# Two-layer transformer with attention, spatial gating and routed experts

A Trainium2 kernel in Tile, and a series of changes to it. Each change is traced through the code, then its result is given.

The kernel takes 512 tokens of width 1024 through an attention layer and a gated spatial layer, each followed by a mixture of 16 experts. In `moe` a loop over units gathers rows from `hdr`, transposes them, runs `gemm1`, `glu`, `to_hT` and `gemm2` on an expert's pieces and stores the result rows, except those of the last two units, in `ydr`; `gemm2` of one unit comes after `gemm1` of the next, with the `hh` tile of the earlier unit kept in `pend`. Tokens beyond the capacity planned for an expert are handled by `more()`, an `If` block on the number of overflow blocks, and `collect` and `combine` add the gated rows to the residual tiles `X`. SBUF and PSUM tiles come from tagged pools with a fixed number of slots, and weights are fetched ahead by a bounded number of pieces. The scheduler derives all semaphores and slot waits from the accesses of the tiles.

## The inputs

The reference program's inputs, by name, type and shape:

~~~text
x: float32 [1, 512, 1024]
c: float32 [1, 1024]
ctx: float32 [1, 256, 1024]
c_ctx: float32 [1024]
w_mod: float32 [2, 1024, 6144]
b_mod: float32 [2, 6144]
ln1_g: float32 [2, 1024]
ln1_b: float32 [2, 1024]
ln2_g: float32 [2, 1024]
ln2_b: float32 [2, 1024]
router_w: float32 [1024, 16]
router_bias: float32 [16]
moe_w1: float32 [2, 16, 1024, 512]
moe_w3: float32 [2, 16, 1024, 512]
moe_w2: float32 [2, 16, 512, 1024]
a_w_qkv: float32 [1, 1024, 1536]
a_w_o: float32 [1, 1024, 1024]
a_sink: float32 [1, 16]
b_w_in: float32 [1, 1024, 2048]
b_b_in: float32 [1, 2048]
b_ln_g: float32 [1, 1024]
b_ln_b: float32 [1, 1024]
b_w_s: float32 [1, 8, 128, 128]
b_b_s: float32 [1, 128, 8]
b_w_out: float32 [1, 1024, 1024]
c_w_in: float32 [0, 1024, 3072]
c_w_conv: float32 [0, 3, 1024]
c_w_out: float32 [0, 1024, 1024]
~~~

## The kernel

This version passes the check below. Parts that the changes do not touch are left out, as marked.

~~~python
import math
from contextlib import ExitStack, contextmanager
import concourse.bass as bass
import concourse.tile as tile
from concourse import mybir
from concourse._compat import with_exitstack
F32 = mybir.dt.float32
F32R = mybir.dt.float32r
BF = mybir.dt.bfloat16
I32 = mybir.dt.int32
AF = mybir.ActivationFunctionType
OP = mybir.AluOpType
AX = mybir.AxisListType
ALPHA = 4.0 ** 0.25
EPS = 1e-5
D = 1024
T = 512
NT = 4
E = 16
NEG = -1.0e30
OOB = 16384.0
NS, NP, NU = 28, 12, 8
LOOK = 25
VIS = ([(-1, 128), (-1, 128), (0, 128), (1, 128), (6, 64), (7, 64), (2, 128), (3, 128), (8, 64), (9, 64), (4, 128),
        (5, 128), (10, 64), (11, 64), (12, 64), (13, 64)],
       [(-1, 128), (-1, 128), (4, 64), (5, 64), (0, 320), (6, 64), (1, 256), (7, 64), (8, 64), (2, 192), (9, 64),
        (3, 128), (10, 64), (11, 64), (12, 64), (13, 64)])
NOV = 10
NR = E - 2
def units_of(l):
    r, row = [], NOV * 128
    for v, (_, cap) in enumerate(VIS[l]):
        for o in range(0, cap, 128):
            r.append((v, o, min(128, cap - o), row))
            row += r[-1][2]
    return r, row
UNITS = [units_of(l)[0] for l in range(2)]
ZR = [units_of(l)[1] - 128 for l in range(2)]
C_ID, C_COS, C_SIN, C_T16, C_PAIR, C_MISC, C_CAP, C_KEEP = 0, 128, 384, 640, 896, 912, 944, 1072
C_MP, C_MN, C_IOTA, C_TRI, C_SEL, C_SELX, C_END = 1072, 1200, 1328, 1456, 1584, 1712, 1840
def make_consts():
# ... lines 42 to 53 left out
    sgn = np.tile(np.concatenate([-np.ones(16), np.ones(16)]), 2)[None, :]
    a[:, C_COS:C_COS + 256] = cos.reshape(4, 128, 64).transpose(1, 0, 2).reshape(128, 256)
    a[:, C_SIN:C_SIN + 256] = (sin * sgn).reshape(4, 128, 64).transpose(1, 0, 2).reshape(128, 256)
    a[:, C_IOTA:C_IOTA + 128] = i[None, :]
    a[:, C_TRI:C_TRI + 128] = (i[:, None] < i[None, :])
    a[:, C_SEL:C_SEL + 128] = (i % 32 == 0)[:, None]
    a[:, C_SELX:C_SELX + 128] = (i % 32 == 16)[:, None]
    o = np.arange(16)
    a[:, C_T16:C_T16 + 256] = (o[None, :] <= o[:, None]).astype(np.float32).reshape(1, 256)
    j = np.arange(4)
    a[:, C_PAIR:C_PAIR + 16] = (j[None, :] < j[:, None]).astype(np.float32).reshape(1, 16)
    a[:, C_MISC] = i
    a[:, C_MISC + 1:C_MISC + 5] = j[None, :]
# ... lines 67 to 79 left out
def hybrid_kernel(ctx: ExitStack, tc: tile.TileContext, A, out):
    nc = tc.nc
    V, SC, PE, GP, SP = nc.vector, nc.scalar, nc.tensor, nc.gpsimd, nc.sync
    cst = ctx.enter_context(tc.tile_pool(name="cst", bufs=1))
    S = ctx.enter_context(tc.tile_pool(name="s", bufs=NS))
    XP = ctx.enter_context(tc.tile_pool(name="xp", bufs=6))
    sm = ctx.enter_context(tc.tile_pool(name="sm", bufs=1))
    ps = ctx.enter_context(tc.tile_pool(name="ps", bufs=2, space=bass.MemoryType.PSUM))
    dr = ctx.enter_context(tc.tile_pool(name="dr", bufs=1, space=bass.MemoryType.DRAM))
    pass
    uid = [0]
    def nid():
        uid[0] += 1
        return uid[0]
    def slot(shape, dt=F32, nm="s"):
        return S.tile(shape, dt, name=f"{nm}{nid()}", tag="s")
    def xslot(shape, dt=F32, nm="x"):
        return XP.tile(shape, dt, name=f"{nm}{nid()}", tag="x")
    def pslot():
        return PP[0].tile([128, 640], F32, name=f"P{nid()}", tag="P")
    def hslot(shape, dt=F32, nm="h"):
        return PP[0].tile(shape, dt, name=f"{nm}{nid()}", tag="h")
    def uslot(shape, dt=F32, nm="u"):
        return PP[0].tile(shape, dt, name=f"{nm}{nid()}", tag="u")
    def psA():
        return ps.tile([128, 1024], F32, name=f"pa{nid()}", tag="A", bufs=2)
    def psB():
        return ps.tile([128, 512], F32, name=f"pb{nid()}", tag="B", bufs=2)
    def psT(dt=F32):
        return ps.tile([128, 512], dt, name=f"pt{nid()}", tag="T", bufs=2)
    def small(shape, dt=F32, nm="m", bufs=2):
        return sm.tile(shape, dt, name=f"{nm}_{nid()}", tag=nm, bufs=bufs)
    def tt2(shape, dt=F32, nm="t"):
        return sm.tile(shape, dt, name=f"{nm}_{nid()}", tag="t2", bufs=9)
# ... lines 114 to 118 left out
    for j in range(48):
        pieces += [("mt", 1, j)]
        if 20 <= j < 20 + 2 * NOV and j % 2:
            pieces += [("zero", (j - 20) // 2)]
    pieces += [("wo", j) for j in range(8)]
    def moe_pieces(l):
        r, us = [], UNITS[l]
        def use(v, js):
            r.extend(p for p in [("moe", l, v, j) for j in js] if p not in r)
        for i, (v, o, n, row) in enumerate(us):
            use(v, range(8))
            if i:
                use(us[i - 1][0], range(8, 12))
            if i == 1:
                use(v, range(8, 12))
        use(us[-1][0], range(8, 12))
        return r
# ... lines 136 to 140 left out
    KSPLIT = ("qkv", "wo", "winv", "winu", "wout")
    raws, pairs, wdma = {}, {}, [None]
    issued, nsplit = [0], [0]
    LS, LR = [4], [8]
    limit = [pos["moe", 0, 2, 0]]
    regs = {}
    def issue(n):
# ... lines 148 to 168 left out
    def fetch(l, r, j, t):
        if (l, r) not in regs:
            regs[l, r] = nc.values_load(RT[l]["int"][0:1, r:r + 1], engines=[mybir.EngineType.SP], min_val=0,
                                        max_val=E - 1, skip_runtime_bounds_check_because=why)
        SP.dma_start(t, A["moe"][l, bass.ds(regs[l, r], 1), j].rearrange("a p n -> (a p) n"))
    def split(src):
        hi = slot([128, 1024], F32R, "wh")
        lo = slot([128, 1024], F32R, "wl")
        SC.copy(hi, src)
        V.tensor_sub(lo, src, hi.bitcast(F32))
        return hi, lo
    def ensure_split(n):
        while nsplit[0] < min(n, limit[0]):
            p = pieces[nsplit[0]]
            if p[0] not in KSPLIT:
                if p[0] == "zero":
                    issue(nsplit[0] + 1)
                elif nsplit[0] not in used:
                    return
            else:
                issue(nsplit[0] + 1)
                pairs[p] = split(raws[p])
            nsplit[0] += 1
    used = set()
    def raw(*p):
        i = pos[p]
        used.add(i)
        issue(i + 1)
        return raws[p]
    def hl(*p):
        ensure_split(pos[p] + 1)
        return pairs[p]
    def adv(*p):
        i = pos[p]
        issue(i + 1 + LR[0])
        ensure_split(i + 1 + LS[0])
        issue(i + 1 + LS[0] + LR[0])
    zero = cst.tile([128, 128], F32, name="zero")
    GP.memset(zero, 0.0)
    cols = cst.tile([128, 328], F32, name="cols")
# ... lines 209 to 217 left out
    cc = cst.tile([128, C_KEEP], F32, name="cc")
    SP.dma_start(cc, A["consts"][:, :C_KEEP])
    issue(10)
    sinkv = cst.tile([128, 16], F32, name="sinkv")
    SP.dma_start(sinkv, A["sink"].to_broadcast([128, 16]))
    rb = cst.tile([128, 16], F32, name="rb")
    SP.dma_start(rb, A["rbias"].to_broadcast([128, 16]))
    onesf = cst.tile([128, 128], F32, name="onesf")
    GP.memset(onesf, 1.0)
    idf = cc[:, C_ID:C_ID + 128]
    cs = cst.tile([128, 8, 32], F32, name="cs")
    SC.activation(cs[:, :, 0:16], cvec[:, 0:8, None].to_broadcast([128, 8, 16]), AF.Silu)
    SC.activation(cs[:, :, 16:32], cvec[:, 8:16, None].to_broadcast([128, 8, 16]), AF.Silu)
    sel2 = cst.tile([128, 2], F32R, name="sel2")
    V.tensor_copy(sel2[:, 0:1], ct[:, C_SEL - C_KEEP:C_SEL - C_KEEP + 1])
    V.tensor_copy(sel2[:, 1:2], ct[:, C_SELX - C_KEEP:C_SELX - C_KEEP + 1])
    idr = cst.tile([128, 128], F32R, name="idr")
    V.tensor_copy(idr, idf)
    idb = cst.tile([128, 128], BF, name="idb")
    V.tensor_copy(idb, idf)
    mk = cst.tile([128, 2, 128], BF, name="mk")
    V.tensor_copy(mk.rearrange("p a b -> p (a b)"), ct[:, C_MP - C_KEEP:C_MP - C_KEEP + 256])
    iotab = cst.tile([128, 128], BF, name="iotab")
    V.tensor_copy(iotab, ct[:, C_IOTA - C_KEEP:C_IOTA - C_KEEP + 128])
    trib = cst.tile([128, 128], BF, name="trib")
    V.tensor_copy(trib, ct[:, C_TRI - C_KEEP:C_TRI - C_KEEP + 128])
    onesb = cst.tile([128, 128], BF, name="onesb")
    V.memset(onesb, 1.0)
    selr = cst.tile([128, 128], F32R, name="selr")
    V.tensor_copy(selr, ct[:, C_SEL - C_KEEP:C_SEL - C_KEEP + 128])
    nsink = cst.tile([128, 16], F32, name="nsink")
    V.tensor_scalar(nsink, sinkv, -1.0, None, op0=OP.mult)
    aux = cst.tile([128, 4, 4], BF, name="aux")
# ... lines 251 to 254 left out
    mdr = dr.tile([8, D], F32, name="mdr")
    hdr = dr.tile([T, D], F32, name="hdr")
    ydr = dr.tile([max(ZR) + 1, D], F32, name="ydr")
    for z in ZR:
        SP.dma_start(ydr[z:z + 1, :].rearrange("o (a b) -> (o a) b", b=128), zero[0:8, :])
    mcol = cst.tile([128, 16, 2], F32, name="mcol")
    mv = [cst.tile([128, 48], F32, name=f"mv{l}") for l in range(2)]
# ... lines 262 to 311 left out
    def load_row(ap, nm="row", alloc=slot, q=SC):
        t = alloc([128, D], F32, nm)
        q.dma_start(t, ap.to_broadcast([128, D]))
        return t
# ... lines 316 to 322 left out
    def hsplit(src, hi, lo, k, col, n):
        g, b = mcol[:, 8 + k, col:col + 1], mcol[:, k, col:col + 1]
        tmp = tt2([128, 512], F32, "ht")[:, :n]
        V.tensor_scalar(tmp, src, g, b, op0=OP.mult, op1=OP.add)
        SC.activation(hi, src, AF.Identity, bias=b, scale=g)
        V.tensor_sub(lo, tmp, hi.bitcast(F32))
    cT, hT = {}, {}
    att = ExitStack()
    PP = [att.enter_context(tc.tile_pool(name="ph", bufs=8))]
# ... lines 332 to 347 left out
    def proj(p, h, i, w, c):
        r = slice(i * 128, (i + 1) * 128)
        for j in range(4):
            wh, wl = hl(w, 4 * c + j)
            for kk in range(2):
                k = 2 * j + kk
                hh, hlo = h[k]
                o = slice(kk * 512, kk * 512 + 512)
                PE.matmul(p, hh[:, r], wh[:, o], start=(k == 0), stop=False)
                PE.matmul(p, hh[:, r], wl[:, o], start=False, stop=False)
                PE.matmul(p, hlo[:, r], wh[:, o], start=False, stop=(k == 7))
# ... lines 359 to 379 left out
    def flush():
        while todo:
            todo.pop(0)()
# ... lines 383 to 414 left out
    def gem(n):
        for _ in range(n):
            if nmod[0] < 96:
                gemt(nmod[0] // 48, nmod[0] % 48)
                nmod[0] += 1
# ... lines 420 to 431 left out
        def tail():
            for s in range(2):
                pt = psT(F32R)
                for h in range(4):
                    PE.transpose(pt[:, h * 128:(h + 1) * 128], qbs[s][:, h].rearrange("p a d -> p (a d)"), idr)
                (SC.copy if s == 0 else V.tensor_copy)(qT[c, t][:, s * 4:s * 4 + 4, :],
                                                       pt.bitcast(F32).rearrange("p (g n) -> p g n", g=4))
# ... lines 439 to 445 left out
    OT = {}
    LR[0] = 6
    def att_unit(t, p, prev):
# ... lines 449 to 452 left out
        P = {}
# ... lines 454 to 499 left out
            def mm(i=i, kb=kb, tl=tl):
                for a in range(2):
                    g = 2 * p + a
                    PE.matmul(po[a * 64:(a + 1) * 64, :], Vt[kb // 3][:, kb % 3, g * 64:(g + 1) * 64], tl[:, a, :],
                              start=(i == 0), stop=(i == nb - 1), skip_group_check=True)
# ... lines 505 to 520 left out
    PP[0] = att.enter_context(tc.tile_pool(name="pp", bufs=NP))
# ... lines 522 to 531 left out
    PP[0] = ctx.enter_context(tc.tile_pool(name="pu", bufs=NU))
    def ln_stats(z, w):
        st = small([128, 2, 6], F32, w + "st")
        for i in range(2):
            V.bn_stats(st[:, i, :], z[:, i * 512:(i + 1) * 512])
        return ln_rstd(st, w)
    def ln_rstd(st, w):
        mv = small([128, 2], F32, w + "mv")
        V.bn_aggr(mv, st)
        v = small([128, 3], F32, w + "nv")
        V.tensor_scalar(v[:, 0:1], mv[:, 1:2], EPS, None, op0=OP.add)
        y = newton([v[:, i:i + 1] for i in range(3)], w)
        nmr = small([128, 1], F32, w + "nm")
        V.scalar_tensor_tensor(nmr, mv[:, 0:1], -1.0, y, op0=OP.mult, op1=OP.mult)
        return y, nmr
    @contextmanager
    def in_order(*engines):
        traced = nc.cur_bb.bb.instructions
        n = len(traced)
        yield
        before = {}
        for i in traced[n:]:
            for e in engines:
                if i.engine == e.engine:
                    if e in before:
                        tc.add_manual_dep(i, before[e].name, mybir.DependencyInfo(
                            mybir.DependencyClass.NoSync, mybir.DependencyReason.DATA), reason="order")
                    before[e] = i
    def last_norm(l, X, py, gf):
        R = RT[l]
# ... lines 562 to 568 left out
        def rows(t, u, y):
            for n in range(2):
                PE.matmul(o[t][n], R["oT"][n * 64:n * 64 + 64, u, t * 128:(t + 1) * 128], y[n * 64:n * 64 + 64, :],
                          start=(u == 0), stop=(u == 1))
        for t in range(4):
            rows(t, 0, R["yp"])
        def add(t, n):
            ns = slice(n * 512, n * 512 + 512)
            V.scalar_tensor_tensor(X[t][:, ns], o[t][n], 1.0, X[t][:, ns], op0=OP.mult, op1=OP.add,
                                   accum_out=s[:, t, n:n + 1])
        def mean(t):
            V.tensor_scalar(nmu[:, t:t + 1], s[:, t, 0:1], s[:, t, 1:2], -1.0 / D, op0=OP.add, op1=OP.mult)
            for n in range(2):
                j = tt2([128, 512], F32, "sq")
                SC.activation(j, X[t][:, n * 512:n * 512 + 512], AF.Square, bias=nmu[:, t:t + 1],
                              accum_out=q[:, t, n:n + 1])
        def var(t):
            w = v[t // 2][:, 0, t % 2:t % 2 + 1]
            V.tensor_scalar(w, q[:, t, 0:1], q[:, t, 1:2], 1.0 / D, op0=OP.add, op1=OP.mult)
            V.tensor_scalar(w, w, EPS, None, op0=OP.add)
        def norm(i):
            var(2 * i)
            var(2 * i + 1)
            y = newton([v[i][:, k] for k in range(3)], "x", 2)
            nmr = small([128, 2], F32, "xm")
            V.tensor_mul(nmr, nmu[:, 2 * i:2 * i + 2], y)
            return y, nmr
# ... lines 596 to 622 left out
    RT = {}
    NG = [ZR[l] // 128 + 1 - NOV for l in range(2)]
    def ln1_rows(l):
        ga = load_row(mdr[l * 4:l * 4 + 1, :], alloc=uslot)
        G = load_row(mdr[l * 4 + 2:l * 4 + 3, :], alloc=uslot)
        B = load_row(mdr[l * 4 + 1:l * 4 + 2, :], alloc=uslot)
# ... lines 629 to 634 left out
        SC.mul(g1, g1, ALPHA)
        SC.mul(b1, b1, ALPHA)
        gc = small([128, 8], F32, "gc", 1)
        bc = small([128, 8], F32, "bc", 1)
# ... lines 639 to 649 left out
        R = {}
# ... lines 651 to 659 left out
        RT[l] = R
        return ga, g1, b1, G, B
    def out_half(l, name, n, lh, x, ga, t, lg):
        p = psA()[:, 0:512]
        for j in range(4):
            wh, wl = hl(name, 4 * n + j)
            for i in range(2):
                c = j * 2 + i
                o = slice(i * 512, i * 512 + 512)
                PE.matmul(p, lh(t, c, 0), wh[:, o], start=(c == 0), stop=False)
                PE.matmul(p, lh(t, c, 0), wl[:, o], start=False, stop=False)
                PE.matmul(p, lh(t, c, 1), wh[:, o], start=False, stop=(c == 7))
        ns = slice(n * 512, n * 512 + 512)
        tmp = tt2([128, 512], F32, "oz")
        V.tensor_mul(tmp, p, ga[:, ns])
        V.scalar_tensor_tensor(x[:, ns], x[:, ns], ALPHA, tmp, op0=OP.mult, op1=OP.add)
        def logits():
            pt = psT()
            for k in range(4):
                PE.transpose(pt[:, k * 128:(k + 1) * 128], x[:, n * 512 + k * 128:n * 512 + (k + 1) * 128], idf)
            zt = tt2([128, 512], F32, "zt")
            SC.copy(zt, pt)
            for k in range(4):
                PE.matmul(lg[:, t * 16:(t + 1) * 16], zt[:, k * 128:(k + 1) * 128], RT[l]["rwg"][:, n * 4 + k, :],
                          start=(t + n + k == 0), stop=(n + k == 4), skip_group_check=True)
        return logits
    def route(l, s):
        R = RT[l]
# ... lines 688 to 691 left out
        def order(v, n, r, a, b):
            vj = v[:, :, None, :].to_broadcast([128, n, 4, 4])
            vi = v[:, :, :, None].to_broadcast([128, n, 4, 4])
            V.tensor_tensor(a, vj, vi, op=OP.is_equal)
            V.tensor_tensor(a, a, pair[:, None, :, :].to_broadcast([128, n, 4, 4]), op=OP.mult)
            V.tensor_tensor(b, vj, vi, op=OP.is_gt)
            V.tensor_add(a, a, b)
            V.tensor_reduce(r, a, axis=AX.X, op=OP.add)
# ... lines 700 to 720 left out
    def plan(l):
        R = RT[l]
        iota = cc[:, C_MISC + 8:C_MISC + 8 + NR]
        pp = psB()[:, :16]
        for t in range(4):
            PE.matmul(pp, onesb, R["sel"][:, t, :], start=(t == 0), stop=(t == 3))
        cu = small([128, NR], F32, "pcu", 1)
        V.scalar_tensor_tensor(cu, pp[:, 2:], 16.0, iota, op0=OP.mult, op1=OP.subtract)
        a = tt2([128, NR, NR], F32, "pa")
        V.tensor_tensor(a, cu[:, None, :].to_broadcast([128, NR, NR]), cu[:, :, None].to_broadcast([128, NR, NR]),
                        op=OP.is_gt)
        rk = small([128, NR], F32, "prk", 1)
        V.tensor_reduce(rk, a, axis=AX.X, op=OP.add)
        pm = R["pm"] = small([128, NR, NR], F32, "ppm", 1)
        V.tensor_tensor(pm, rk[:, None, :].to_broadcast([128, NR, NR]), iota[:, :, None].to_broadcast([128, NR, NR]),
                        op=OP.is_equal)
        q = tt2([128, NR, NR], F32, "pq")
        V.tensor_tensor(q, pm, cc[:, None, C_MISC + 10:C_MISC + 10 + NR].to_broadcast([128, NR, NR]), op=OP.mult)
        eb = small([128, NR], F32, "peb", 1)
        V.tensor_reduce(eb, q, axis=AX.X, op=OP.add)
        R["int"] = small([128, NR + 1], I32, "pint", 1)
        V.tensor_copy(R["int"][:, 0:NR], eb)
        con = cc[:, C_CAP + 64 * l:C_CAP + 64 * l + 32].rearrange("p (a e) -> p a e", a=2)
        cb = R["cb"] = small([128, 2, 16], F32, "pcb", 1)
        V.tensor_copy(cb[:, :, 0:2], con[:, :, 0:2])
        q = tt2([128, 2, NR, NR], F32, "pq")
        V.tensor_tensor(q, pm.rearrange("p r e -> p e r")[:, None].to_broadcast([128, 2, NR, NR]),
                        con[:, :, None, 2:].to_broadcast([128, 2, NR, NR]), op=OP.mult)
        V.tensor_reduce(cb[:, :, 2:], q, axis=AX.X, op=OP.add)
        ov = small([128, 16], F32, "pov", 1)
        V.tensor_tensor(ov, pp, cb[:, 0, :], op=OP.subtract)
        nb = R["nb"] = small([128, 16], F32, "pnb", 1)
        V.tensor_scalar(nb, ov, 0.5, None, op0=OP.is_gt)
        for lim in (128.5, 256.5):
            V.scalar_tensor_tensor(nb, ov, lim, nb, op0=OP.is_gt, op1=OP.add)
        no = small([128, 1], F32, "pno", 1)
        V.tensor_reduce(no, nb, axis=AX.X, op=OP.add)
        V.tensor_copy(R["int"][:, NR:], no)
        R["n"] = nc.values_load(R["int"][0:1, NR:], min_val=0, max_val=NOV, skip_runtime_bounds_check_because=why)
        def places():
            kr = R["kr"] = small([128, 4, 16], F32, "pkr", 1)
            V.tensor_copy(kr[:, :, 0:2], R["key"][:, :, 0:2])
            for i in range(2):
                ts = slice(2 * i, 2 * i + 2)
                q = tt2([128, 2, NR, NR], F32, "pq")
                V.tensor_tensor(q, R["key"][:, ts, None, 2:].to_broadcast([128, 2, NR, NR]),
                                pm[:, None].to_broadcast([128, 2, NR, NR]), op=OP.mult)
                V.tensor_reduce(kr[:, ts, 2:], q, axis=AX.X, op=OP.add)
        def rows():
            def al(x):
                return x[:, None, :].to_broadcast([128, 4, 16])
            cum = R["cum"] = small([128, 16], F32, "pcm", 1)
            q = tt2([128, 16, 16], F32, "pq")
            V.tensor_tensor(q, cc[:, C_T16:C_T16 + 256].rearrange("p (a b) -> p a b", a=16),
                            nb[:, None, :].to_broadcast([128, 16, 16]), op=OP.mult)
            V.tensor_reduce(cum, q, axis=AX.X, op=OP.add)
            dl = small([128, 16], F32, "pdl", 1)
            V.tensor_sub(dl, cum, nb)
            V.scalar_tensor_tensor(dl, dl, 128.0, cb[:, 0, :], op0=OP.mult, op1=OP.subtract)
            V.tensor_sub(dl, dl, cb[:, 1, :])
            m = small([128, 4, 16], F32, "pm", 1)
            V.tensor_tensor(m, R["key"], al(cb[:, 0, :]), op=OP.is_ge)
            V.tensor_tensor(m, m, al(dl), op=OP.mult)
            Q = small([128, 4, 16], F32, "pQ", 1)
            V.tensor_tensor(Q, R["key"], al(cb[:, 1, :]), op=OP.add)
            V.tensor_add(Q, Q, m)
            V.scalar_tensor_tensor(Q, Q, 4096.0, R["sel"], op0=OP.add, op1=OP.mult)
            ab = small([128, 2, 4], F32, "pab", 1)
            V.tensor_reduce(ab[:, 0, :], Q, axis=AX.X, op=OP.max)
            V.tensor_reduce(ab[:, 1, :], Q, axis=AX.X, op=OP.add)
            V.tensor_sub(ab[:, 1, :], ab[:, 1, :], ab[:, 0, :])
            is_a = R["isa"] = small([128, 4, 16], F32, "pia", 1)
            V.tensor_tensor(is_a, Q, ab[:, 0, :, None].to_broadcast([128, 4, 16]), op=OP.is_equal)
            V.tensor_scalar(ab, ab, -4096.0, None, op0=OP.add)
            mv_ = small([128, 2, 4], F32, "pmv", 1)
            V.tensor_scalar(mv_, ab, ZR[l] - 0.5, None, op0=OP.is_lt)
            V.scalar_tensor_tensor(mv_, ab, -float(ZR[l]), mv_, op0=OP.add, op1=OP.mult)
            R["row"] = small([128, 2, 4], I32, "prow", 1)
            V.tensor_scalar(R["row"], mv_, float(ZR[l]), None, op0=OP.add)
        def gates():
# ... lines 801 to 812 left out
            for u in range(2):
                q = tt2([128, 4, NR], F32, "pq")
                r = VIS[l][u - 2][0]
                V.tensor_tensor(q, g[:, :, 2:], pm[:, None, r, :].to_broadcast([128, 4, NR]), op=OP.mult)
                V.tensor_reduce(R["gl"][:, u, :], q, axis=AX.X, op=OP.add)
        return places, rows, gates
    def tokens(gi, hot, n):
        p = psB()
        for i in range(n):
            for t in range(4):
                oh = small([128, 128], BF, "oh", 6)
                hot(oh, i, t)
                PE.matmul(p[:, i * 4:i * 4 + 4], oh, aux[:, t, :], start=(i == 0 and t == 0), stop=(t == 3),
                          skip_group_check=True)
        r = small([128, NOV, 4], F32, "sr")[:, :n]
        V.tensor_copy(r.rearrange("p a b -> p (a b)"), p[:, :n * 4])
        ix = small([128, NOV], F32, "six")[:, :n]
        iv = small([128, NOV], F32, "siv")[:, :n]
        V.scalar_tensor_tensor(ix, r[:, :, 1], 128.0, r[:, :, 0], op0=OP.mult, op1=OP.add)
        V.tensor_scalar(iv, r[:, :, 2], -OOB, OOB, op0=OP.mult, op1=OP.add)
        V.tensor_add(gi, ix, iv)
    def slots(l, g0, g1):
        R = RT[l]
        def hot(oh, i, t):
            for v, o, n, row in UNITS[l]:
                c = row - (NOV + g0 + i) * 128
                if 0 <= c < 128:
                    k = R["key"][:, t, v:v + 1] if v < 2 else R["kr"][:, t, VIS[l][v][0] + 2:VIS[l][v][0] + 3]
                    V.tensor_scalar(oh[:, c:c + n], iotab[:, :n], k, -float(o), op0=OP.subtract, op1=OP.is_equal)
        tokens(R["gi"][:, g0:g1], hot, g1 - g0)
    last = [None]
    def gather(gi, xg=None):
        if xg is None:
            xg = uslot([128, D], F32, "xg")
        GP.memset(xg, 0.0)
        last[0] = GP.indirect_dma_start(out=xg, out_offset=None, in_=hdr,
                                        in_offset=bass.IndirectOffsetOnAxis(ap=gi, axis=0),
                                        bounds_check=T - 1, oob_is_err=False)
        return xg
    def to_xT(xg, xt=None):
        xt = xt or uslot([128, 8, 128], F32, "xt")
        for a in range(2):
            pt = psT()
            for k in range(4):
                c = (a * 4 + k) * 128
                PE.transpose(pt[:, k * 128:(k + 1) * 128], xg[:, c:c + 128], idf)
            (SC.copy if a else V.tensor_copy)(xt[:, a * 4:a * 4 + 4, :], pt.rearrange("p (k n) -> p k n", k=4))
        return xt
    def gemm1(n, xt, c, get, adv):
        p = psA() if n == 128 else psB()
        for k in range(8):
            w = get(k)
            for h in range(2):
                o = p[:, h * 512:h * 512 + 512] if n == 128 else p[h * 64:h * 64 + 64, :]
                PE.matmul(o.rearrange("p (m c) -> p m c", m=2), xt[:, k, c:c + n],
                          w.rearrange("p (m h c) -> p h m c", m=2, h=2)[:, h], start=(k == 0), stop=(k == 7),
                          skip_group_check=True)
            adv()
        return p
    def glu(n, p):
        m = n // 64
        s = tt2([128, m, 256], F32, "si")
        pv = p.rearrange("p (h c) -> p h c", h=m)
        SC.activation(s, pv[:, :, :256], AF.Silu)
        V.tensor_mul(s, s, pv[:, :, 256:])
        return s
    def to_hT(n, s):
        pt = psT()
        m = n // 32
        sv = s.rearrange("p h c -> p (h c)")
        for k in range(m):
            PE.transpose(pt[:, k * 128:(k + 1) * 128], sv[:, k * 128:(k + 1) * 128], idf)
        hh = tt2([128, m * 128], F32, "hh")
        SC.copy(hh, pt[:, :m * 128])
        if n == 128:
            return [hh[:, f * 128:(f + 1) * 128] for f in range(4)]
        return [hh[:, f % 2 * 128 + f // 2 * 64:f % 2 * 128 + f // 2 * 64 + 64] for f in range(4)]
    def gemm2(n, ht, get, adv):
        py = psA() if n == 128 else psB()
        for f in range(4):
            w = get(8 + f)
            for h in range(2):
                o = py[:, h * 512:h * 512 + 512] if n == 128 else py[h * 64:h * 64 + 64, :]
                PE.matmul(o, ht[f], w[:, h * 512:h * 512 + 512], start=(f == 0), stop=(f == 3), skip_group_check=True)
            adv()
        return py
    def store(n, row, py, gf, ys=None):
        ys = ys or uslot([128, n * 8], F32, "ys")
        V.tensor_mul(ys, py, gf[n])
        if n == 128:
            GP.dma_start(ydr[row:row + 128, :], ys)
        else:
            for h in range(2):
                GP.dma_start(ydr[row:row + 64, h * 512:h * 512 + 512], ys[h * 64:h * 64 + 64, :])
    def last_slots(l):
        R = RT[l]
# ... lines 909 to 924 left out
    def collect(l, a, alloc):
        R = RT[l]
        for t in range(4):
            R["y", t, a] = alloc([128, D], F32, "y")
            GP.indirect_dma_start(out=R["y", t, a], out_offset=None, in_=ydr[:ZR[l] + 1, :],
                                  in_offset=bass.IndirectOffsetOnAxis(ap=R["row"][:, a, t:t + 1], axis=0),
                                  bounds_check=ZR[l], oob_is_err=False)
    def combine(l, a, X):
        R = RT[l]
        for t in range(4):
            V.scalar_tensor_tensor(X[t], R["y", t, a], R["g"][:, a, t:t + 1], X[t], op0=OP.mult, op1=OP.add)
    def moe(l, rest, X):
        R = RT[l]
        gfr = mdr[l * 4 + 3:l * 4 + 4, :]
        gf = {128: load_row(gfr, alloc=xslot), 64: xslot([128, 512], F32, "gfh")}
        for h in range(2):
            SC.dma_start(gf[64][h * 64:h * 64 + 64, :], gfr[:, h * 512:h * 512 + 512].to_broadcast([64, 512]))
        xg = {}
        for g in range(2):
            slots(l, g, g + 1)
            xg[g] = gather(R["gi"][:, g:g + 1])
        places, rows, gates = plan(l)
        with tc.issue_after(last[0].ins):
            rest(0, 2)
        more(l, gf)
        first = pos["moe", l, 0, 0]
        limit[0] = len(pieces) if l else pos["winu", 0]
        done = [0]
        units = UNITS[l]
        n = len(units)
        xt = {0: to_xT(xg[0])}
        pend = None
        def stage(i):
            v = units[i][0]
            lastuse = i + 1 == n or units[i + 1][0] != v
            def adv():
                if lastuse:
                    done[0] += 1
                    issue(first + done[0] + LOOK)
            return lambda j: raw("moe", l, v, j), adv
        def fin():
            i, ht = pend
            py = gemm2(units[i][2], ht, *stage(i))
            if i < n - 2:
                store(units[i][2], units[i][3], py, gf)
            elif i == n - 2:
                R["yp"] = slot([128, 512], F32, "ys")
                V.scalar_tensor_tensor(R["yp"], py, R["gs"][:, 0:1], gf[64], op0=OP.mult, op1=OP.mult)
            return py
        for i, (v, o, m, row) in enumerate(units):
            g, c = row // 128 - NOV, row % 128
            p = gemm1(m, xt[g], c, *stage(i))
            s = glu(m, p)
            if i == 0:
                places()
                slots(l, 2, 4)
                rows()
            if c == 0 and g + 2 < NG[l]:
                xg[g + 2] = gather(R["gi"][:, g + 2:g + 3])
                if i == 0:
                    with tc.issue_after(last[0].ins):
                        rest(2, 4)
            if c + m == 128 and g + 1 < NG[l]:
                xt[g + 1] = to_xT(xg[g + 1])
                if i and g + 3 < NG[l]:
                    slots(l, g + 3, g + 4)
            if i == n // 2:
                gates()
            if i == n - 4:
                last_slots(l)
            if pend:
                fin()
            if i == n - 2:
                collect(l, 1, uslot)
                collect(l, 0, slot)
            if i == n - 1:
                combine(l, 1, X)
            pend = (i, to_hT(m, s))
        py = fin()
        combine(l, 0, X)
        limit[0] = len(pieces) if l else pos["moe", 1, 2, 0]
        return py, gf[64]
    def more(l, gf):
        R = RT[l]
        n, nb, cb = R["n"], R["nb"], R["cb"]
        ys = uslot([128, D], F32, "ys")
        xg = uslot([128, D], F32, "xg")
        xt = uslot([128, 8, 128], F32, "xt")
        pre = [slot([128, 1024], F32, "over") for _ in range(3)]
        e16 = cc[:, C_MISC + 8:C_MISC + 8 + NOV]
        cum, sh = small([128, 16], F32, "oc", 1), [128, NOV, 16]
        one, eo = small(sh, F32, "oo", 1), small([128, NOV], F32, "oe", 1)
        ko, off = small([128, 4, NOV], F32, "ok", 1), small([128, 16], F32, "of", 1)
        oi, oj = small([128, NOV], I32, "oi", 1), small([128, NOV], I32, "oj", 1)
        def lists():
            q = tt2([128, 16, 16], F32, "pq")
            V.tensor_tensor(q, cc[:, C_T16:C_T16 + 256].rearrange("p (a b) -> p a b", a=16),
                            nb[:, None, :].to_broadcast([128, 16, 16]), op=OP.mult)
            V.tensor_reduce(cum, q, axis=AX.X, op=OP.add)
            q = tt2(sh, F32, "pq")
            V.tensor_tensor(q, cum[:, None, :].to_broadcast(sh), e16[:, :, None].to_broadcast(sh), op=OP.is_le)
            V.tensor_reduce(eo, q, axis=AX.X, op=OP.add)
            V.tensor_scalar(eo, eo, 15.0, None, op0=OP.min)
            V.tensor_copy(oi, eo)
            V.tensor_tensor(one, eo[:, :, None].to_broadcast(sh),
                            cc[:, None, C_MISC + 8:C_MISC + 24].to_broadcast(sh), op=OP.is_equal)
            V.tensor_sub(off, cum, nb)
            V.scalar_tensor_tensor(off, off, -128.0, cb[:, 0, :], op0=OP.mult, op1=OP.add)
            q = tt2(sh, F32, "pq")
            V.tensor_tensor(q, one, off[:, None, :].to_broadcast(sh), op=OP.mult)
            V.tensor_reduce(eo, q, axis=AX.X, op=OP.add)
            V.scalar_tensor_tensor(eo, e16, 128.0, eo, op0=OP.mult, op1=OP.add)
            for t in range(4):
                q = tt2(sh, F32, "pq")
                V.tensor_tensor(q, one, R["key"][:, t, None, :].to_broadcast(sh), op=OP.mult)
                V.tensor_reduce(ko[:, t, :], q, axis=AX.X, op=OP.add)
            V.tensor_tensor(ko, ko, eo[:, None, :].to_broadcast([128, 4, NOV]), op=OP.subtract)
            def hot(oh, i, t):
                V.tensor_scalar(oh, iotab, ko[:, t, i:i + 1], None, op0=OP.is_equal)
            tokens(oj, hot, NOV)
        def block(i):
            gather(oj[:, i:i + 1], xg)
            e = nc.values_load(oi[0:1, i:i + 1], engines=[mybir.EngineType.SP], min_val=0, max_val=E - 1,
                               skip_runtime_bounds_check_because=why)
            src = A["moe"][l, bass.ds(e, 1)].rearrange("a j p n -> (a j) p n")
            def get(j):
                SP.dma_start(pre[j % 3], src[j])
                return pre[j % 3]
            to_xT(xg, xt)
            s = glu(128, gemm1(128, xt, 0, get, lambda: None))
            py = gemm2(128, to_hT(128, s), get, lambda: None)
            store(128, i * 128, py, gf, ys)
        with tc.If(n > 0):
            lists()
            block(0)
            for i in range(1, NOV):
                with tc.If(n > i):
                    block(i)
    def mix_out(l, name, X, lh):
        ga, g1, b1, G, B = ln1_rows(l)
        for j in range(8):
            hl(name, j)
# ... lines 1067 to 1070 left out
        for n in range(2):
            for t in range(4):
# ... lines 1073 to 1075 left out
                if n:
                    x = X[t]
                    rstd, nmr = ln_rstd(st[:, t], "a")
                    def sig(t=t, rstd=rstd, nmr=nmr):
                        R = RT[l]
                        u = small([128, 16], F32, "ru")
                        V.scalar_tensor_tensor(u, R["se"], nmr, R["be"], op0=OP.mult, op1=OP.add)
                        V.scalar_tensor_tensor(u, lg[:, t * 16:(t + 1) * 16], rstd, u, op0=OP.mult, op1=OP.add)
                        SC.activation(s[:, t, :], u, AF.Sigmoid)
                    sig()
                    SC.activation(x, x, AF.Identity, bias=nmr, scale=rstd)
                    def to_h(t=t, x=x):
                        h = uslot([128, D], F32, "h")
                        for ns in [slice(0, 1024)] if t < 3 else [slice(0, 512), slice(512, 1024)]:
                            V.tensor_mul(h[:, ns], x[:, ns], G[:, ns])
                            (V if t == 3 else GP).tensor_add(h[:, ns], h[:, ns], B[:, ns])
                        SC.dma_start(hdr[t * 128:(t + 1) * 128, :], h)
                    if t < 3:
                        to_h()
            adv(name, 4 * n + 3)
        issue(pos["moe", l, 2, 0])
        RT[l]["s"] = s
        route(l, s)
        to_h()
        def rest(t0, t1):
            for t in range(t0, t1):
                GP.tensor_mul(X[t], X[t], g1)
                GP.tensor_add(X[t], X[t], b1)
        return rest
    X0 = [xslot([128, D], F32, "x") for _ in range(4)]
    for t in range(4):
        SC.dma_start(X0[t], A["x"][t])
    rest = mix_out(0, "wo", X0, lambda t, c, s: OT[t, c // 4][:, s, (c % 4) * 128:(c % 4 + 1) * 128])
    py, gf = moe(0, rest, X0)
    binv = load_row(A["binv"], alloc=uslot)
    X = X0
    lg2 = load_row(A["ln2_g"][0:1, :], alloc=uslot)
    lb2 = load_row(A["ln2_b"][0:1, :], alloc=uslot)
    for j in range(4):
        hl("winv", j)
# ... lines 1116 to 1123 left out
    def pre(t):
        x = X[t]
        ts = slice(t * 128, (t + 1) * 128)
        for a in range(2):
            pt = psT()
# ... lines 1129 to 1139 left out
            for b in range(2):
# ... lines 1141 to 1143 left out
                f = V.tensor_sub(lo[:, :, ts], tv, hi[:, :, ts].bitcast(F32))
        GP.tensor_mul(x, x, lg2)
        GP.tensor_add(x, x, lb2)
        return f
    def vhalf(t, n):
        ns = slice(n * 512, n * 512 + 512)
        p = psB()
        proj(p, gk, t, "winv", n)
        v = vv[t][:, ns]
        V.tensor_add(v, p, binv[:, ns])
        SC.activation(v, v, AF.Gelu_apprx_tanh)
    def vnorm(t):
        v = vv[t]
        rstd, nmr = ln_stats(v, "c")
        SC.activation(v, v, AF.Identity, bias=nmr, scale=rstd)
    for t, (y, nmr) in zip((0, 2), last_norm(0, X, py, gf)):
        for i in range(2):
            SC.activation(X[t + i], X[t + i], AF.Identity, bias=nmr[:, i:i + 1], scale=y[:, i:i + 1])
    with in_order(V, SC):
        pre(0)
        pre(1)
# ... lines 1165 to 1183 left out
    for f in range(8):
        fs = slice(f * 128, f * 128 + 128)
        V.scalar_tensor_tensor(bs[:, fs], p[:, fs], gcol[:, 8 + f:9 + f], bsr[:, fs], op0=OP.mult, op1=OP.add)
    LS[0], LR[0] = 2, 4
    gated = []
    for f in range(8):
        wh, wl = hl("winu", f)
        p = psB()
        for k in range(8):
            ws = slice(k * 128, k * 128 + 128)
            PE.matmul(p, wh[:, ws], gk[k][0], start=(k == 0), stop=False)
            PE.matmul(p, wh[:, ws], gk[k][1], start=False, stop=False)
# ... lines 1196 to 1211 left out
        gated.append(gp)
    rest = mix_out(1, "wout", X, lambda t, c, s: gated[c][:, s, t * 128:(t + 1) * 128])
    py, gf = moe(1, rest, X)
    g2 = load_row(A["ln2_g"][1:2, :])
    b2 = load_row(A["ln2_b"][1:2, :])
    for t, (y, nmr) in zip((0, 2), last_norm(1, X, py, gf)):
        for i in range(2):
            x = X[t + i]
            SC.activation(x, x, AF.Identity, bias=nmr[:, i:i + 1], scale=y[:, i:i + 1])
            V.tensor_mul(x, x, g2)
            (GP if t == 0 else V).tensor_add(x, x, b2)
            SP.dma_start(out[0, (t + i) * 128:(t + i + 1) * 128, :], x)
def host_arrays(inputs):
# ... lines 1225 to 1227 left out
    c = np.ascontiguousarray
    r["x"] = c(g["x"][0].reshape(4, 128, D))
    r["xT"] = c(g["x"][0].T.reshape(4, 2, 128, T).transpose(0, 2, 1, 3).reshape(4, 128, 1024))
    r["cT"] = c(g["ctx"][0].T.reshape(2, 4, 128, 256).transpose(0, 2, 1, 3).reshape(2, 128, 1024))
    w = g["w_mod"].reshape(2, 2, 4, 128, 24, 256).transpose(0, 4, 1, 3, 2, 5)
    r["mod"] = c(w.reshape(2, 48, 128, 1024)[:1, :16])
    r["mt"] = c(g["w_mod"].transpose(0, 2, 1).reshape(2, 48, 128, 1024))
    r["crow"] = c(g["c"])
    ln = np.stack([g["ln1_g"], g["ln1_b"], g["ln2_g"], g["ln2_b"]], 1)
    r["cols"] = c(np.concatenate([
        g["c"][0].reshape(8, 128).T, g["c_ctx"].reshape(8, 128).T,
        g["b_mod"].reshape(96, 128).T,
        g["b_ln_g"][0].reshape(8, 128).T, g["b_ln_b"][0].reshape(8, 128).T, g["b_b_in"][0, :1024].reshape(8, 128).T,
        ln.reshape(64, 128).T, g["router_w"].reshape(8, 128, 16).transpose(1, 0, 2).reshape(128, 128)], 1))
    for n in ("ln1_g", "ln1_b", "ln2_g", "ln2_b"):
        r[n] = c(g[n])
    r["rbias"] = c(g["router_bias"].reshape(1, 16))
    r["sink"] = c(g["a_sink"].reshape(1, 16))
    w = g["a_w_qkv"][0].reshape(4, 2, 128, 3, 512)[:, :, :, [2, 0, 1]]
    r["qkv"] = c(w.transpose(3, 0, 2, 1, 4).reshape(12, 128, 1024))
    w = g["a_w_o"][0].reshape(2, 2, 4, 64, 1024).transpose(0, 2, 1, 3, 4).reshape(4, 2, 128, 2, 512)
    r["wo"] = c(w.transpose(3, 0, 2, 1, 4).reshape(8, 128, 1024))
    moe = np.empty((2, E, 12, 128, 1024), np.float32)
    moe[:, :, :8, :, :512] = g["moe_w1"].reshape(2, E, 8, 128, 512)
    moe[:, :, :8, :, 512:] = g["moe_w3"].reshape(2, E, 8, 128, 512)
    moe[:, :, 8:] = g["moe_w2"].reshape(2, E, 4, 128, 1024)
    r["moe"] = moe
    w = g["b_w_in"][0].reshape(8, 128, 2048)
    r["winu"] = c(w[:, :, :1024].reshape(8, 128, 8, 128).transpose(2, 1, 0, 3).reshape(8, 128, 1024))
    r["winv"] = c(w[:, :, 1024:].reshape(4, 2, 128, 2, 512).transpose(3, 0, 2, 1, 4).reshape(8, 128, 1024))
    r["binv"] = c(g["b_b_in"][:, 1024:])
    r["ws"] = c(g["b_w_s"][0].transpose(2, 0, 1).reshape(128, 1024))
    r["bs"] = c(g["b_b_s"][0].T.reshape(1, 1024))
    r["wout"] = c(g["b_w_out"][0].reshape(4, 2, 128, 2, 512).transpose(3, 0, 2, 1, 4).reshape(8, 128, 1024))
    r["consts"] = make_consts()
    return r
def kernel(**inputs):
    import concourse.bacc as _bacc
    from concourse.bass_utils import run_bass_kernel_spmd as _run
    nc = _bacc.Bacc("TRN2", target_bir_lowering=False, num_devices=1)
    arrays = host_arrays(inputs)
    A = {k: nc.dram_tensor("in_" + k, a.shape, mybir.dt.from_np(a.dtype), kind="ExternalInput").ap()
         for k, a in arrays.items()}
    out = nc.dram_tensor("out_x", (1, T, D), F32, kind="ExternalOutput").ap()
    with tile.TileContext(nc, schedule_with_timeline_sim=True) as tc:
        hybrid_kernel(tc, A, out)
    r = _run(nc, [{"in_" + k: a for k, a in arrays.items()}], core_ids=[0])
    return r.results[0]["out_x"]
~~~

## The check

Each version is built for the chip and then run in the instruction-level simulator with its race detector on. The run must end, and the outputs must be finite and agree with the reference within bounds. A version can fail by a data race (a PSUM bank conflict among them), a semaphore race, a deadlock, NaN or inf, wrong values, a read of memory that it has not written, or a refusal by the build. The simulator fills memory that was never written with NaN and refuses most reads of bytes that still belong to an earlier tile. Tile gives a tile its slot at its first write; tiles of one tag take their slots in the order in which the code first writes them, while other ready work may be reordered; a deadlock over slots is found when the kernel is built.

## Change 1, to the kernel above

~~~diff
--- before.py
+++ after.py
@@ -19,8 +19,8 @@
 E = 16
 NEG = -1.0e30
 OOB = 16384.0
-NS, NP, NU = 28, 12, 8
-LOOK = 25
+NS, NP, NU = 26, 12, 10
+LOOK = 22
 VIS = ([(-1, 128), (-1, 128), (0, 128), (1, 128), (6, 64), (7, 64), (2, 128), (3, 128), (8, 64), (9, 64), (4, 128),
         (5, 128), (10, 64), (11, 64), (12, 64), (13, 64)],
        [(-1, 128), (-1, 128), (4, 64), (5, 64), (0, 320), (6, 64), (1, 256), (7, 64), (8, 64), (2, 192), (9, 64),
@@ -756,7 +756,6 @@
         no = small([128, 1], F32, "pno", 1)
         V.tensor_reduce(no, nb, axis=AX.X, op=OP.add)
         V.tensor_copy(R["int"][:, NR:], no)
-        R["n"] = nc.values_load(R["int"][0:1, NR:], min_val=0, max_val=NOV, skip_runtime_bounds_check_because=why)
         def places():
             kr = R["kr"] = small([128, 4, 16], F32, "pkr", 1)
             V.tensor_copy(kr[:, :, 0:2], R["key"][:, :, 0:2])
@@ -944,9 +943,7 @@
             slots(l, g, g + 1)
             xg[g] = gather(R["gi"][:, g:g + 1])
         places, rows, gates = plan(l)
-        with tc.issue_after(last[0].ins):
-            rest(0, 2)
-        more(l, gf)
+        rest(0, 4)
         first = pos["moe", l, 0, 0]
         limit[0] = len(pieces) if l else pos["winu", 0]
         done = [0]
@@ -981,9 +978,6 @@
                 rows()
             if c == 0 and g + 2 < NG[l]:
                 xg[g + 2] = gather(R["gi"][:, g + 2:g + 3])
-                if i == 0:
-                    with tc.issue_after(last[0].ins):
-                        rest(2, 4)
             if c + m == 128 and g + 1 < NG[l]:
                 xt[g + 1] = to_xT(xg[g + 1])
                 if i and g + 3 < NG[l]:
@@ -1000,13 +994,16 @@
             if i == n - 1:
                 combine(l, 1, X)
             pend = (i, to_hT(m, s))
+            if i == 3:
+                more(l, gf)
         py = fin()
         combine(l, 0, X)
         limit[0] = len(pieces) if l else pos["moe", 1, 2, 0]
         return py, gf[64]
     def more(l, gf):
         R = RT[l]
-        n, nb, cb = R["n"], R["nb"], R["cb"]
+        nb, cb = R["nb"], R["cb"]
+        n = nc.values_load(R["int"][0:1, NR:], min_val=0, max_val=NOV, skip_runtime_bounds_check_because=why)
         ys = uslot([128, D], F32, "ys")
         xg = uslot([128, D], F32, "xg")
         xt = uslot([128, 8, 128], F32, "xt")
@@ -1099,8 +1096,8 @@
         to_h()
         def rest(t0, t1):
             for t in range(t0, t1):
-                GP.tensor_mul(X[t], X[t], g1)
-                GP.tensor_add(X[t], X[t], b1)
+                V.tensor_mul(X[t], X[t], g1)
+                V.tensor_add(X[t], X[t], b1)
         return rest
     X0 = [xslot([128, D], F32, "x") for _ in range(4)]
     for t in range(4):
~~~

The change resizes NS, NU and LOOK, moves more(), with its load of the count, to after unit 3, and runs rest(0, 4) on the vector engine in one go. Two things are to be checked: whether tags "s" and "u" have slots for pre, ys, xg and xt beside the tiles then live, and whether the hh tile in pend can keep its "t2" slot until fin() reads it.

The loop calls `issue(first + done[0] + LOOK)`, which runs 22 pieces ahead of those done. `pre` adds 3 tiles, and 25 fit in `NS` = 26; `g1` and `b1` are last read by `rest(0, 4)` before the loop. In "u", `xg[5]` and `xt[4]` are waiting for later units after unit 3, and `ys`, `xg` and `xt` of `more()` make five of 10. This place holds.

`pend = (i, to_hT(m, s))` leaves the `hh` of unit 3 live, because its reader is `gemm2` in the `fin()` of pass i = 4, behind `more(l, gf)`. An `If` is scheduled as one discrete unit. Its body writes 7 "t2" tiles in `lists()` and 2 in each of 10 `block` calls, 27 in all, so it needs all of `bufs=9`; `hh` leaves it 8.

Unit 3 of layer 0 has 128 rows, so that `gemm2` writes `py = psA()`. Tag "A" follows code order, and the `psA()` tiles of `block` come first. The block waits for `hh`, `hh` for `gemm2`, and `gemm2` for the block: a deadlock.

Verdict: it deadlocks.

Result: the version deadlocked.

~~~text
DeadlockException: Deadlock detected!
Tile pcb_1704_7596 (needed by I-7597, InstTensorCopy from kernel.py::745) is waiting for a slot of tag 'pcb' of pool 'sm' (bufs=1); all of that tag's slots are held by pcb_792_3498.
Tile row1676_7522 (needed by I-7523, InstDMACopy from kernel.py::314) is waiting for a slot of tag 'x' of pool 'xp' (bufs=6); all of that tag's slots are held by gfh765_3426, row764_3424, x639_2832, x640_2833, x641_2834, x642_2835.
Tile ohf_1291_5664 (needed by I-5665, InstTensorScalarPtr from kernel.py::916) is waiting for a slot of tag 'ohf' of pool 'sm' (bufs=2); all of that tag's slots are held by ohf_1289_5656, ohf_1290_5660.
[cut]
~~~

## Change 2, to the kernel above

~~~diff
--- before.py
+++ after.py
@@ -1099,8 +1099,8 @@
         to_h()
         def rest(t0, t1):
             for t in range(t0, t1):
-                GP.tensor_mul(X[t], X[t], g1)
-                GP.tensor_add(X[t], X[t], b1)
+                V.tensor_mul(X[t], X[t], g1)
+                V.tensor_add(X[t], X[t], b1)
         return rest
     X0 = [xslot([128, D], F32, "x") for _ in range(4)]
     for t in range(4):
~~~

The change moves the multiply by g1 and the addition of b1 in rest from the GPSIMD engine to the vector engine. Two things are to be checked: whether each X[t] update stays after the reads in to_h and before combine when issue_after names a gather on another engine, and whether the slots of g1 and b1 are released without a cycle of waits.

`to_h` reads `x` in `V.tensor_mul(h[:, ns], x[:, ns], G[:, ns])`, and `mix_out` calls it for all four tiles before it returns `rest`. `rest` rewrites `X[t]` in place, and `combine` reads `X[t]` from `i == n - 1` on. `issue_after` adds its edge only to instructions on the gather's engine, so the vector instructions get none. The edge does not carry the data order: the scheduler records the write after the reads in `to_h`, and the read in `combine` after the write, from the accesses to `X[t]`.

`g1` and `b1` are finished by `SC.mul(g1, g1, ALPHA)` and `SC.mul(b1, b1, ALPHA)`. The two vector instructions per `t` first-write no tile, so they wait for no slot, only for inputs made and reads done in `mix_out`. No circle of slot waits can pass through them, and t = 3 releases both rows.

The Trainium skill's page "SBUF — State Buffer" states that a VectorE instruction with two SBUF inputs and a GpSimd read of SBUF block each other; that costs time only.

Verdict: it passes the check.

Result: the version passed the check.

## Change 3, on top of change 2

~~~diff
--- before.py
+++ after.py
@@ -756,7 +756,6 @@
         no = small([128, 1], F32, "pno", 1)
         V.tensor_reduce(no, nb, axis=AX.X, op=OP.add)
         V.tensor_copy(R["int"][:, NR:], no)
-        R["n"] = nc.values_load(R["int"][0:1, NR:], min_val=0, max_val=NOV, skip_runtime_bounds_check_because=why)
         def places():
             kr = R["kr"] = small([128, 4, 16], F32, "pkr", 1)
             V.tensor_copy(kr[:, :, 0:2], R["key"][:, :, 0:2])
@@ -944,9 +943,7 @@
             slots(l, g, g + 1)
             xg[g] = gather(R["gi"][:, g:g + 1])
         places, rows, gates = plan(l)
-        with tc.issue_after(last[0].ins):
-            rest(0, 2)
-        more(l, gf)
+        rest(0, 4)
         first = pos["moe", l, 0, 0]
         limit[0] = len(pieces) if l else pos["winu", 0]
         done = [0]
@@ -981,9 +978,6 @@
                 rows()
             if c == 0 and g + 2 < NG[l]:
                 xg[g + 2] = gather(R["gi"][:, g + 2:g + 3])
-                if i == 0:
-                    with tc.issue_after(last[0].ins):
-                        rest(2, 4)
             if c + m == 128 and g + 1 < NG[l]:
                 xt[g + 1] = to_xT(xg[g + 1])
                 if i and g + 3 < NG[l]:
@@ -1000,13 +994,16 @@
             if i == n - 1:
                 combine(l, 1, X)
             pend = (i, to_hT(m, s))
+            if i == 3:
+                more(l, gf)
         py = fin()
         combine(l, 0, X)
         limit[0] = len(pieces) if l else pos["moe", 1, 2, 0]
         return py, gf[64]
     def more(l, gf):
         R = RT[l]
-        n, nb, cb = R["n"], R["nb"], R["cb"]
+        nb, cb = R["nb"], R["cb"]
+        n = nc.values_load(R["int"][0:1, NR:], min_val=0, max_val=NOV, skip_runtime_bounds_check_because=why)
         ys = uslot([128, D], F32, "ys")
         xg = uslot([128, D], F32, "xg")
         xt = uslot([128, 8, 128], F32, "xt")
@@ -1017,11 +1014,12 @@
         ko, off = small([128, 4, NOV], F32, "ok", 1), small([128, 16], F32, "of", 1)
         oi, oj = small([128, NOV], I32, "oi", 1), small([128, NOV], I32, "oj", 1)
         def lists():
-            q = tt2([128, 16, 16], F32, "pq")
+            buf = tt2([128, 256], F32, "pq").rearrange("p (a b) -> p a b", b=16)
+            q = buf
             V.tensor_tensor(q, cc[:, C_T16:C_T16 + 256].rearrange("p (a b) -> p a b", a=16),
                             nb[:, None, :].to_broadcast([128, 16, 16]), op=OP.mult)
             V.tensor_reduce(cum, q, axis=AX.X, op=OP.add)
-            q = tt2(sh, F32, "pq")
+            q = buf[:, :NOV, :]
             V.tensor_tensor(q, cum[:, None, :].to_broadcast(sh), e16[:, :, None].to_broadcast(sh), op=OP.is_le)
             V.tensor_reduce(eo, q, axis=AX.X, op=OP.add)
             V.tensor_scalar(eo, eo, 15.0, None, op0=OP.min)
@@ -1030,12 +1028,12 @@
                             cc[:, None, C_MISC + 8:C_MISC + 24].to_broadcast(sh), op=OP.is_equal)
             V.tensor_sub(off, cum, nb)
             V.scalar_tensor_tensor(off, off, -128.0, cb[:, 0, :], op0=OP.mult, op1=OP.add)
-            q = tt2(sh, F32, "pq")
+            q = buf[:, :NOV, :]
             V.tensor_tensor(q, one, off[:, None, :].to_broadcast(sh), op=OP.mult)
             V.tensor_reduce(eo, q, axis=AX.X, op=OP.add)
             V.scalar_tensor_tensor(eo, e16, 128.0, eo, op0=OP.mult, op1=OP.add)
             for t in range(4):
-                q = tt2(sh, F32, "pq")
+                q = buf[:, :NOV, :]
                 V.tensor_tensor(q, one, R["key"][:, t, None, :].to_broadcast(sh), op=OP.mult)
                 V.tensor_reduce(ko[:, t, :], q, axis=AX.X, op=OP.add)
             V.tensor_tensor(ko, ko, eo[:, None, :].to_broadcast([128, 4, NOV]), op=OP.subtract)
~~~

The change moves more(), with its load of the count, to after unit 3, makes one rest(0, 4) call, and lets lists() reuse one tile, buf. Two things are to be checked: whether each reuse of buf is ordered after the reduction that reads its previous contents, and whether the hh tile in pend can keep its "t2" slot through all tt2 tiles of more() until fin().

In `lists()` each write of `q` is a `V.tensor_tensor`, and the next line is the `V.tensor_reduce` that reads it into `cum`, `eo` or `ko`. `buf[:, :NOV, :]` covers 160 of the 256 elements of `buf`, so the scheduler sees each later write overlap the bytes just read and records a write after a read. Both sit on the vector queue, and the scheduler derives the semaphore waits between them from these accesses. The reuse holds.

The body of the `If` now takes one tile for `buf` and an `si` and an `hh` in each of 10 `block` calls: 21 "t2" tiles for `bufs=9`. It is scheduled as one discrete unit, so it needs all nine slots to start. At i = 3, `pend = (i, to_hT(m, s))` keeps the `hh` of unit 3, and 8 slots are left.

That `hh` is read by `gemm2` in `fin()` at i = 4. The unit has 128 rows in layer 0, so `gemm2` writes a `psA()` tile, which tag order places after those of `block`. The block waits for `hh`, `hh` for `gemm2`, `gemm2` for the block.

Verdict: it deadlocks.

Result: the version deadlocked.

~~~text
DeadlockException: Deadlock detected!
Tile pcb_1698_7590 (needed by I-7591, InstTensorCopy from kernel.py::745) is waiting for a slot of tag 'pcb' of pool 'sm' (bufs=1); all of that tag's slots are held by pcb_792_3498.
Tile row1670_7516 (needed by I-7517, InstDMACopy from kernel.py::314) is waiting for a slot of tag 'x' of pool 'xp' (bufs=6); all of that tag's slots are held by gfh765_3426, row764_3424, x639_2832, x640_2833, x641_2834, x642_2835.
Tile ohf_1288_5664 (needed by I-5665, InstTensorScalarPtr from kernel.py::916) is waiting for a slot of tag 'ohf' of pool 'sm' (bufs=2); all of that tag's slots are held by ohf_1286_5656, ohf_1287_5660.
[cut]
~~~

## Change 4, to the kernel above

~~~diff
--- before.py
+++ after.py
@@ -1006,7 +1006,8 @@
         return py, gf[64]
     def more(l, gf):
         R = RT[l]
-        n, nb, cb = R["n"], R["nb"], R["cb"]
+        nb, cb = R["nb"], R["cb"]
+        n = nc.values_load(R["int"][0:1, NR:], min_val=0, max_val=NOV, skip_runtime_bounds_check_because=why)
         ys = uslot([128, D], F32, "ys")
         xg = uslot([128, D], F32, "xg")
         xt = uslot([128, 8, 128], F32, "xt")
~~~

The change makes more() load the overflow count from R["int"] itself, while plan still makes its own load into R["n"]. Two things are to be checked: whether R["int"][0:1, NR:] holds the finished count when more() loads it, and whether the engines have registers enough for both loads in each layer.

`plan` forms the count with `V.tensor_reduce(no, nb, axis=AX.X, op=OP.add)` and stores it with `V.tensor_copy(R["int"][:, NR:], no)`. `R["int"]` has 15 columns; `NR:` is column 14, and the expert list fills only `0:NR`. Both loads stand after that copy in the code and read `R["int"][0:1, NR:]`, so the scheduler makes each wait for it. No printed line writes this tile again within the layer, and the next layer's `plan` takes a new tile of tag "pint" with one slot, whose first write waits for these reads. Both loads return the same finished count.

The replaced line held the only printed read of `R["n"]`. The register loaded in `plan` therefore has no later use, and its life ends with its load. Of the two counts one per layer stays live, from the load in `more()` to `with tc.If(n > i):` with i = 9.

`more()` is called in straight-line code, and its load names no `engines`. Each engine has `n` before it meets `with tc.If(n > 0):`.

Verdict: it passes the check.

Result: the version passed the check.

## Change 5, to the kernel above

~~~diff
--- before.py
+++ after.py
@@ -1000,6 +1000,8 @@
             if i == n - 1:
                 combine(l, 1, X)
             pend = (i, to_hT(m, s))
+            if i == 3:
+                more(l, gf)
         py = fin()
         combine(l, 0, X)
         limit[0] = len(pieces) if l else pos["moe", 1, 2, 0]
~~~

The change adds a call of more() after unit 3 and keeps the earlier call before the unit loop. Two things are to be checked: whether a second pass over the overflow blocks leaves the same rows in ydr for collect, and whether the hh tile in pend can keep its "t2" slot through every tt2 tile of that second call until fin() reads it.

`block(i)` gathers from `hdr` by `oj` and stores to rows `i * 128` onward. Nothing between the two calls rewrites `hdr`, `nb`, `cb` or `R["key"]`, so the second pass builds the same lists and writes the same values to the same rows. `collect` runs at `i == n - 2`, after both. This place holds.

The first call stands before the loop, where no `hh` is kept for a later pass. The second stands behind `pend = (i, to_hT(m, s))` at i = 3, so the `hh` of unit 3 holds a "t2" slot until `fin()` of pass i = 4 reads it in `gemm2`. The `If` is one discrete unit whose body writes 7 "t2" tiles in `lists()` and 2 in each of 10 blocks, 27 in all. It needs all of `bufs=9` to start and finds 8.

In layer 0 unit 3 has 128 rows, so its `gemm2` writes `py = psA()`. Tag "A" is first written in code order, and the `psA()` tiles of the second call's blocks come earlier. The block waits for `hh`, `hh` waits for `gemm2`, and `gemm2` waits for the block. The build cannot order them.

Verdict: it deadlocks.

Result: the version deadlocked.

~~~text
DeadlockException: Deadlock detected!
Tile pcb_1838_8465 (needed by I-8466, InstTensorCopy from kernel.py::745) is waiting for a slot of tag 'pcb' of pool 'sm' (bufs=1); all of that tag's slots are held by pcb_792_3498.
Tile row1810_8391 (needed by I-8392, InstDMACopy from kernel.py::314) is waiting for a slot of tag 'x' of pool 'xp' (bufs=6); all of that tag's slots are held by gfh765_3426, row764_3424, x639_2832, x640_2833, x641_2834, x642_2835.
Tile ohf_1428_6539 (needed by I-6540, InstTensorScalarPtr from kernel.py::917) is waiting for a slot of tag 'ohf' of pool 'sm' (bufs=2); all of that tag's slots are held by ohf_1426_6531, ohf_1427_6535.
[cut]
~~~

## Change 6, to the kernel above

~~~diff
--- before.py
+++ after.py
@@ -1248,8 +1248,10 @@
     w = g["a_w_o"][0].reshape(2, 2, 4, 64, 1024).transpose(0, 2, 1, 3, 4).reshape(4, 2, 128, 2, 512)
     r["wo"] = c(w.transpose(3, 0, 2, 1, 4).reshape(8, 128, 1024))
     moe = np.empty((2, E, 12, 128, 1024), np.float32)
-    moe[:, :, :8, :, :512] = g["moe_w1"].reshape(2, E, 8, 128, 512)
-    moe[:, :, :8, :, 512:] = g["moe_w3"].reshape(2, E, 8, 128, 512)
+    for h in range(2):
+        hs = slice(h * 256, h * 256 + 256)
+        moe[:, :, :8, :, h * 512:h * 512 + 256] = g["moe_w1"].reshape(2, E, 8, 128, 512)[..., hs]
+        moe[:, :, :8, :, h * 512 + 256:h * 512 + 512] = g["moe_w3"].reshape(2, E, 8, 128, 512)[..., hs]
     moe[:, :, 8:] = g["moe_w2"].reshape(2, E, 4, 128, 1024)
     r["moe"] = moe
     w = g["b_w_in"][0].reshape(8, 128, 2048)
~~~

The change reorders the first eight host pieces of each expert in moe, so that 256-column halves of moe_w1 and moe_w3 alternate. Two things are to be checked: whether the rearrange of w in gemm1 gives each h the moe_w1 columns of one half followed by the matching moe_w3 columns, and whether the product in glu reaches gemm2 in the row order of moe_w2.

`w.rearrange("p (m h c) -> p h m c", m=2, h=2)[:, h]` reads column m * 512 + h * 256 + c. For h = 0 these are columns 0 to 255 and 512 to 767, for h = 1 columns 256 to 511 and 768 to 1023. The new host loop puts half 0 of `moe_w1` at 0, half 0 of `moe_w3` at 256, half 1 of `moe_w1` at 512 and half 1 of `moe_w3` at 768. So h = 0 receives both halves of `moe_w1`, and h = 1 both halves of `moe_w3`. The layout is interleaved once on the host and once more in `gemm1`.

`glu` takes Silu of `pv[:, :, :256]` and multiplies by `pv[:, :, 256:]`. It now multiplies Silu of one `moe_w1` half by the other `moe_w1` half, and does the same within `moe_w3`.

The order towards `gemm2` is intact: for 128 rows column h * 256 + c of `s`, for 64 rows column c of row group h, meets piece 8 + f with f = 2h + c // 128, and `moe_w2` keeps its rows. But all 512 products are finite wrong values, for each expert in both layers, so the output is wrong.

Verdict: it gives wrong values.

Result: the version gave wrong values.

~~~text
output 0 (1, 512, 1024): relative error 1.255e-01 (under 2e-2 is asked for); farthest at (0, 281, 67): -4.223792552947998 for -5.50605583190918
~~~

## Change 7, to the kernel above

~~~diff
--- before.py
+++ after.py
@@ -756,7 +756,6 @@
         no = small([128, 1], F32, "pno", 1)
         V.tensor_reduce(no, nb, axis=AX.X, op=OP.add)
         V.tensor_copy(R["int"][:, NR:], no)
-        R["n"] = nc.values_load(R["int"][0:1, NR:], min_val=0, max_val=NOV, skip_runtime_bounds_check_because=why)
         def places():
             kr = R["kr"] = small([128, 4, 16], F32, "pkr", 1)
             V.tensor_copy(kr[:, :, 0:2], R["key"][:, :, 0:2])
@@ -944,9 +943,7 @@
             slots(l, g, g + 1)
             xg[g] = gather(R["gi"][:, g:g + 1])
         places, rows, gates = plan(l)
-        with tc.issue_after(last[0].ins):
-            rest(0, 2)
-        more(l, gf)
+        rest(0, 4)
         first = pos["moe", l, 0, 0]
         limit[0] = len(pieces) if l else pos["winu", 0]
         done = [0]
~~~

The change removes the load of R["n"] in plan and the call of more() in moe, and replaces rest(0, 2) there with rest(0, 4). Two things are to be checked: whether the ydr rows that collect reads for overflowing tokens are still written, and whether each X[t] is scaled by g1 and shifted by b1 exactly once per layer, given the rest call in the unit loop.

Expert results reach `ydr` rows 0 to 1279 through `store(128, i * 128, py, gf, ys)` in `block`, and `block` runs only inside `more()`. With the call gone, no overflow result is stored there, and a token that `rows()` sends to such a row loses that expert's output. This fault needs an expert whose `nb` is above 0, so it depends on the routed counts.

The new `rest(0, 4)` multiplies `X[0]` to `X[3]` by `g1` and adds `b1`. The loop still holds its own call: unit 0 has row 1280, so g = 0 and c = 0, and `if c == 0 and g + 2 < NG[l]:` is true with `NG[0]` = 12. At `i == 0` it therefore runs `rest(2, 4)` as well. `X[0]` and `X[1]` are updated once, `X[2]` and `X[3]` twice.

For tokens 256 to 511 the residual becomes (X * g1 + b1) * g1 + b1, where `g1` carries `ALPHA`, about 1.414. `combine` adds expert rows at their true size, so the ratio of the two is wrong, and a later normalisation cannot restore it. This happens in both layers whatever the routing, and the values stay finite but wrong.

Verdict: it gives wrong values.

Result: the version gave wrong values.

~~~text
output 0 (1, 512, 1024): relative error 3.305e-02 (under 2e-2 is asked for); farthest at (0, 457, 1005): -2.542330026626587 for -3.095494508743286
~~~
